# A change to a kernel

A Trainium2 kernel in raw Bass. Each change is traced through the code before it is run; then its result is given, and at the end why.

## The inputs

From the reference program:

~~~python
D_MODEL = 1024
BATCH = 1
SEQ = 512
DEPTH = 1
D_LRU = 1024
LRU_HEADS = 16
LRU_HEAD_DIM = D_LRU // LRU_HEADS
CONV_WIDTH = 4
LRU_C = 8.0
D_POOL = 512
POOL_WINDOWS = (2, 4, 8, 16)
POOL_GROUPS = len(POOL_WINDOWS)
POOL_GROUP_DIM = D_POOL // POOL_GROUPS
D_IN = 2 * D_LRU + D_POOL + 2 * D_MODEL
N_GROUPS = 4
EXPERTS_PER_GROUP = 8
N_EXPERTS = N_GROUPS * EXPERTS_PER_GROUP
TOP_K_EXPERT = 2
D_EXPERT = 512
EXPERT_BLOCK = 256
PLE_DIM = 256
EPS = 1e-6
kernel_name = "hybrid_rglru_pool_hmoe_ple"
_drawn_inputs = setup_inputs
def setup_inputs(seed: int = 0) -> dict:
    key = jax.random.key(seed)
    ks = jax.random.split(key, 32)
    L, D = DEPTH, D_MODEL
    nrm = lambda k, shape, scale: jax.random.normal(k, shape, jnp.float32) * scale
    a_lo, a_hi = 0.9 ** (1.0 / LRU_C), 0.999 ** (1.0 / LRU_C)
    a0 = jax.random.uniform(ks[9], (L, D_LRU), jnp.float32, a_lo, a_hi)
    return {
        "x": nrm(ks[0], (BATCH, SEQ, D), 1.0),
        "p": nrm(ks[1], (DEPTH, BATCH, SEQ, PLE_DIM), 1.0),
        "norm_mix_g": 1.0 + nrm(ks[2], (L, D), 0.05),
        "w_in": nrm(ks[3], (L, D, D_IN), D ** -0.5),
        "conv_w": nrm(ks[4], (L, CONV_WIDTH, D_LRU), CONV_WIDTH ** -0.5),
        "conv_b": nrm(ks[5], (L, D_LRU), 0.02),
        "w_rg": nrm(ks[6], (L, LRU_HEADS, LRU_HEAD_DIM, LRU_HEAD_DIM), LRU_HEAD_DIM ** -0.5),
        "b_rg": nrm(ks[7], (L, D_LRU), 0.02),
        "w_ig": nrm(ks[8], (L, LRU_HEADS, LRU_HEAD_DIM, LRU_HEAD_DIM), LRU_HEAD_DIM ** -0.5),
        "b_ig": nrm(ks[10], (L, D_LRU), 0.02),
        "lru_lambda": jnp.log(a0) - jnp.log1p(-a0),
        "w_pool": nrm(ks[11], (L, POOL_GROUPS, POOL_GROUP_DIM, POOL_GROUP_DIM), POOL_GROUP_DIM ** -0.5),
        "pool_scale": 1.0 + nrm(ks[12], (L, D_POOL), 0.05),
        "w_up_a": nrm(ks[13], (L, D_LRU, D), D_LRU ** -0.5),
        "w_up_b": nrm(ks[14], (L, D_POOL, D), D_POOL ** -0.5),
        "w_out": nrm(ks[15], (L, D, D), D ** -0.5),
        "norm_ffn_g": 1.0 + nrm(ks[16], (L, D), 0.05),
        "w_router_group": nrm(ks[17], (L, D, N_GROUPS), D ** -0.5),
        "b_router_group": nrm(ks[18], (L, N_GROUPS), 0.01),
        "w_router_expert": nrm(ks[19], (L, D, N_EXPERTS), D ** -0.5),
        "b_router_expert": nrm(ks[20], (L, N_EXPERTS), 0.01),
        "w_gate_e": nrm(ks[21], (L, N_EXPERTS, D, D_EXPERT), D ** -0.5),
        "w_up_e": nrm(ks[22], (L, N_EXPERTS, D, D_EXPERT), D ** -0.5),
        "w_down_e": nrm(ks[23], (L, N_EXPERTS, D_EXPERT, D), D_EXPERT ** -0.5),
        "norm_ple_g": 1.0 + nrm(ks[24], (L, D), 0.05),
        "w_ple": nrm(ks[25], (L, PLE_DIM, D), PLE_DIM ** -0.5),
        "w_ple_gate": nrm(ks[26], (L, D, D), D ** -0.5),
        "final_norm_g": 1.0 + nrm(ks[27], (D,), 0.05),
    }
def setup_inputs(seed=0):
    import zlib
    import numpy as np
    out = dict(_drawn_inputs(seed))
    spreads = {}
    factors = {'b_rg': 23.68,
     'b_ig': 17.827,
     'b_router_group': 3.137,
     'b_router_expert': 3.835,
     'norm_ple_g': 6.846}
    for name, (base, spread) in spreads.items():
        noise = np.random.default_rng([zlib.crc32(name.encode()), seed]).standard_normal(out[name].shape)
        drawn = base * np.exp(spread * noise) if base else spread * noise
        out[name] = __import__('jax').numpy.asarray(drawn.astype(out[name].dtype))
    for name, factor in factors.items():
        out[name] = (out[name] * factor).astype(out[name].dtype)
    return out
~~~

## The kernel

This version passes the check below. Parts that the changes do not touch are left out, as marked.

~~~python
from contextlib import ExitStack
import concourse.bass as bass
from concourse import mybir
ALU = mybir.AluOpType
ACT = mybir.ActivationFunctionType
AX = mybir.AxisListType
F32 = mybir.dt.float32
F32R = mybir.dt.float32r
BF16 = mybir.dt.bfloat16
I32 = mybir.dt.int32
U32 = mybir.dt.uint32
P = 128
# ... lines 13 to 18 left out
SLOT = 4096
LEAD = 9
C = 64
BIG = 1e30
def build(nc, x, p, norm_mix_g, w_in, conv_w, conv_b, w_rg, b_rg, w_ig, b_ig, lru_lambda, w_pool, pool_scale,
          w_up_a, w_up_b, w_out, norm_ffn_g, w_router_group, b_router_group, w_router_expert, b_router_expert,
          w_gate_e, w_up_e, w_down_e, norm_ple_g, w_ple, w_ple_gate, final_norm_g, out):
    _, S, D = x.shape
    TT = S // P
    KD = D // P
    NX = conv_w.shape[2] // P
    NB = w_up_b.shape[1] // P
    NG = b_router_group.shape[1]
    NE = b_router_expert.shape[1]
    PG = NE // NG
    FE = w_gate_e.shape[3]
    KF = FE // P
    KP = p.shape[3] // P
    NL = NG + NE
    HALF = D // 2
    FAR = 4096
    PAIRS = NE // 2
# ... lines 41 to 48 left out
    blocks = [("xa", 0, KD), ("xb", 0, KD), ("ya", 0, KD), ("ga", 0, KD), ("xa", 4, KD), ("gb", 0, KD), ("ya", 4, KD),
# ... lines 50 to 55 left out
    halves = [(n, h) for n, (_, _, kt) in enumerate(blocks) for h in range(kt // 4)]
    block_of = {}
    tiles = []
    for n, (kind, first, _) in enumerate(blocks):
# ... lines 60 to 66 left out
    with ctx:
# ... lines 68 to 121 left out
        def high_half(n, h):
# ... lines 123 to 125 left out
        def low_half(n, h):
# ... lines 127 to 135 left out
        def rows_high(i):
            return r2_r[:, i * D:(i + 1) * D].rearrange("p (k q) -> p k q", k=KD)
        def rows_low(i):
            return (r4_r[:, D:2 * D] if i == 0 else r1_r[:, (i - 1) * D:i * D]).rearrange("p (k q) -> p k q", k=KD)
        def h1_by_k(i):
            return h1[:, i, :].rearrange("p (q k) -> p k q", k=KD)
        h1_whole = ring[:, 0, :].rearrange("p (i d) -> p i d", i=TT)
        pick = sb("pick", [P, TT, TEAM, C], F32R)
        hT = sb("hT", [P, KF, 2 * C])
# ... lines 145 to 156 left out
        before = sb("before", [P, P], BF16)
# ... lines 158 to 168 left out
        lg = sb("lg", [P, TT, NL])
        gain_col = sb("gain_col", [P, KD])
        ple_gain_col = sb("ple_gain_col", [P, KD])
        g4 = sb("g4", [P, 4, TT, NG])
        t4 = sb("t4", [P, 12, TT])
        def by_expert(at):
            return at.rearrange("p (i e) -> p i e", i=TT)
        el = by_expert(sig[:, 0:TT * NE])
# ... lines 177 to 188 left out
        factor = sb("factor", [P, PAIRS, 2])
        bank = [ctx.enter_context(nc.psum_tensor(f"bank{b}", [P, 512], F32)) for b in range(8)]
# ... lines 191 to 199 left out
        first_half_used = sem("first_half_used")
# ... lines 201 to 219 left out
        high_ready = sem("high_ready")
        low_ready = {"pool": sem("pool_low_ready"), "vector": sem("vector_low_ready")}
        ut_low = sem("ut_low")
        tile_done = sem("tile_done")
# ... lines 224 to 253 left out
        merged_low_ready = sem("merged_low_ready")
        h1_ready = sem("h1_ready")
        wrt_ready = sem("wrt_ready")
        rows_psum = sem("rows_psum")
# ... lines 258 to 262 left out
        scores_psum = sem("scores_psum")
        scores_ready = sem("scores_ready")
# ... lines 265 to 273 left out
        rows_high_ready = sem("rows_high_ready")
        rows_low_ready = sem("rows_low_ready")
# ... lines 276 to 324 left out
        bank_read = {"xa": conv_done, "xb": xb_copied, "ya": ya_used, "ga": gate_a_ready, "ua": up_a_used,
                     "gb": gate_b_ready, "ub": up_b_used, "out": h1_ready}
        def split_high(act, n, h):
            act.wait_ge(half_in[n % 2][h], 16 * sum(1 for m, g in halves if m <= n and m % 2 == n % 2 and g == h))
            nc.scalar.activation(high_half(n, h), whole_half(n, h), ACT.Copy).then_inc(high_ready, 1)
        def split_low(eng, api, n, h):
            eng.wait_ge(high_ready, halves.index((n, h)) + 1)
            api.tensor_tensor(low_half(n, h), whole_half(n, h), high_half(n, h),
                              ALU.subtract).then_inc(low_ready[low_engine[n, h]], 1)
        gate_steps = [(h, slice(k, k + KD // 2)) for h in range(2) for k in (0, KD // 2)]
        def gate_low(dve, step):
            h, ks = gate_steps[step]
            dve.wait_ge(pg_high_ready, step + 1)
            for k in range(ks.start, ks.stop):
                ins = nc.vector.scalar_tensor_tensor(out=gate_part("low", h)[:, k, :], in0=gate_part("whole", h)[:, k, :],
# ... lines 340 to 349 stand in the diff
        def wslot(n, k):
            return expert_slots[n % LEAD].rearrange("p (k f) -> p k f", k=k)
        wple = ring[:, 2, 0:KP * D].rearrange("p (k n) -> p k n", k=KP)
        p_rows = ring[:, 2, KP * D:KP * D + TT * KP * P].rearrange("p (i n) -> p i n", i=TT)
        pT = ring[:, 2, KP * D + TT * KP * P:KP * D + 2 * TT * KP * P].rearrange("p (k t) -> p k t", k=KP)
        def y_back(i, k):
            at = (2 * (i % 2) + k) * D
            return ring[:, 7 - 4 * (i // 2), at:at + D]
# ... lines 358 to 366 left out
        def gate_part(kind, h):
            of = {"whole": (ring[:, 5, :], r3[:, :])[h], "low": (slot_r[5], r3_r)[h][:, :], "high": slot_r[6 - 6 * h][:, :]}[kind]
# ... lines 369 to 377 left out
        def _(sp):
# ... lines 379 to 389 left out
            def load_part(n, first, last, landed_):
                which, e = loads[n]
                src = (w_gate_e, w_up_e, w_down_e)[which][0, e].rearrange("(p k) n -> p (k n)", p=P)
                part = slice(first * SLOT // 4, last * SLOT // 4)
                sp.dma_start(expert_slots[n % LEAD][:, part], src[:, part]).then_inc(landed_, 16)
            def small_loads():
# ... lines 396 to 402 left out
                for w, src in enumerate((w_rg, w_ig)):
# ... lines 404 to 407 left out
                sp.dma_start(wrt[:, :, 0:NG], w_router_group[0].rearrange("(p k) n -> p k n", p=P)).then_inc(lru_in, 16)
                sp.dma_start(gain_col[:, :], norm_ffn_g[0].rearrange("(p k) -> p k", p=P)).then_inc(lru_in, 16)
                sp.dma_start(ple_gain_col[:, :], norm_ple_g[0].rearrange("(p k) -> p k", p=P)).then_inc(lru_in, 16)
                sp.dma_start(wrt[:, :, NG:NL], w_router_expert[0].rearrange("(p k) n -> p k n", p=P)).then_inc(lru_in, 16)
                sp.dma_start(brt[:, 0:NG], b_router_group[0].partition_broadcast(P)).then_inc(lru_in, 16)
                sp.dma_start(brt[:, NG:NL], b_router_expert[0].partition_broadcast(P)).then_inc(lru_in, 16)
            for n, h in halves:
# ... lines 415 to 417 left out
                if n >= 2:
                    sp.wait_ge(tile_done, 4 * (n - 1))
# ... lines 420 to 426 left out
            for n in range(1, LEFT_LAST.start):
                sp.wait_ge(tile_done, 4 * (FIRST_OUT if n < 3 else FIRST_OUT + 1))
                load_expert(n)
            sp.wait_ge(first_half_used, 1)
            for n in LEFT_LAST:
                load_part(n, 0, 2, slot_full[n])
            sp.wait_ge(tile_done, 4 * len(blocks))
# ... lines 434 to 503 left out
            for q in range(2 * TT - 1):
                i, h = (q // 2, q % 2) if q < 2 * TT - 2 else (TT - 1, 1)
                part = slice(h * HALF, (h + 1) * HALF)
                sp.wait_ge(final_ready, q + 1)
                sp.dma_start(out[0, i * P:(i + 1) * P, part], result(i)[:, part]).then_inc(stored, 16)
            sp.wait_ge(stored, 16 * 2 * TT)
        @block.gpsimd
        def _(pool):
            steps = 0
            def after(ins):
                nonlocal steps
                steps += 1
                ins.then_inc(pool_step, 1)
                pool.wait_ge(pool_step, steps)
# ... lines 518 to 522 left out
            nc.gpsimd.affine_select(out=ident[:, :], in_=ident[:, :], compare_op=ALU.not_equal, fill=1.0, base=0,
# ... lines 524 to 539 left out
            after(nc.gpsimd.affine_select(out=fold[:, :], in_=fold[:, :], compare_op=ALU.not_equal, fill=1.0, base=0,
                                          pattern=[[-1, NL]], channel_multiplier=1))
            nc.gpsimd.affine_select(out=fold[:, :], in_=fold[:, :], compare_op=ALU.not_equal, fill=1.0, base=-64,
                                    pattern=[[-1, NL]], channel_multiplier=1).then_inc(fold_ready, 1)
            def low(n):
# ... lines 545 to 547 left out
            low(0)
            low(1)
            pool.wait_ge(prm_ready, 2)
            for g, w in enumerate(WINDOWS):
                if g == 3:
                    low(4)
                pool.wait_ge(xb_copied, g + 1)
                src, b, s = xbp[:, g, :], 0, 1
                while s < w:
                    dst = wsum[:, b, :]
                    after(nc.gpsimd.tensor_tensor(dst[:, PAD:W], src[:, PAD:W], src[:, PAD - s:W - s], ALU.add))
                    src, b, s = dst, 1 - b, 2 * s
                dst = wsum[:, b, :]
                after(nc.gpsimd.tensor_scalar(dst[:, PAD:W], src[:, PAD:W], 1.0 / w, None, ALU.mult))
                after(nc.gpsimd.tensor_tensor(dst[:, PAD:PAD + w], src[:, PAD:PAD + w], rcount[:, 0:w], ALU.mult))
                nc.gpsimd.tensor_tensor(xbp[:, g, PAD:W], dst[:, PAD:W], xbp[:, g, PAD:W],
# ... lines 564 to 569 stand in the diff
            last_row = pool.to_reg(2 * S - 1)
            def release_row(n0, m):
                pool.wait_ge(scattered[m % 2], n0 * 8 + 16 * (m // 2 + 1))
                pool.sem_inc(row_free, 1)
            with pool.Fori(0, rounds) as r:
                n0 = pool.snap(r * PAIRS)
                for m in range(PAIRS):
                    pool.wait_ge(y_stored, n0 * 2 + (2 * m + 4))
# ... lines 578 to 586 left out
        def _(act):
            steps = 0
            def after(ins):
                nonlocal steps
                steps += 1
                ins.then_inc(act_chain, 1)
                act.wait_ge(act_chain, steps)
# ... lines 594 to 598 left out
            def copy_transposed(q, dst, banks):
                i, h = q // 2, q % 2
                act.wait_ge(ut_psum, q + 1)
                dst_k = dst[:, 4 * h:4 * h + 4, (i % TT) * P:(i % TT + 1) * P]
                nc.scalar.activation(dst_k, bank[banks[q % 4]][:, :].rearrange("p (k t) -> p k t", k=4),
                                     ACT.Copy).then_inc(ut_ready, 1)
# ... lines 605 to 619 left out
            nc.scalar.activation(diag_high, diag, ACT.Copy).then_inc(diag_high_ready, 1)
            split_high(act, 1, 0)
            def conv_tap(c):
                t = position["xa", c]
                act.wait_ge(tile_done, t + 1)
# ... lines 625 to 629 left out
            def xc_split(c):
# ... lines 631 to 633 left out
                nc.scalar.activation(xc_high(c), xc[:, c % 4, :], ACT.Copy).then_inc(xc_high_ready, 1)
# ... lines 635 to 647 left out
            def pool_copy(g):
                t = position["xb", g]
                act.wait_ge(tile_done, t + 1)
                nc.scalar.activation(xbp[:, g, PAD:W], bank[t % 4][:, :], ACT.Copy).then_inc(xb_copied, 1)
            def gelu(c):
                t = position["ya", c]
                b = c % 2
                act.wait_ge(tile_done, t + 1)
# ... lines 656 to 660 left out
            def ha_split(c):
# ... lines 662 to 664 left out
                nc.scalar.activation(ha_high(c), ha[:, c, :], ACT.Copy).then_inc(ha_high_ready, 1)
            def pool_scaled(g):
                act.wait_ge(mixed, g + 1)
                nc.scalar.activation(hb_high[:, g, :], bank[4 + g][:, :], ACT.Copy,
                                     scale=prm[:, 8 * NX + g:8 * NX + g + 1]).then_inc(hb_ready, 1)
            def merge_gate(kind, j):
                t = position[kind, j]
                act.wait_ge(tile_done, t + 1)
# ... lines 673 to 680 left out
            def merged_split(j):
                act.wait_ge(merged_sum, j + 1)
                nc.scalar.activation(merged_high[:, j, :], merged[:, j, :], ACT.Copy).then_inc(merged_high_ready, 1)
            for t, (kind, c) in enumerate(tiles):
                n = t // 4
                if t >= 1 and tiles[t - 1][0] == "xa":
                    xc_split(tiles[t - 1][1])
# ... lines 688 to 691 left out
                elif t >= 1 and (n + 1, t % 4) in halves:
# ... lines 693 to 709 left out
                if t >= LAG and tiles[t - LAG][0] == "xa":
                    lru_gates(tiles[t - LAG][1])
            def row_norm(i):
                after(nc.scalar.activation(junk[:, :], h1[:, i, :], ACT.Square, accum_out=ssq[:, TT + i:TT + i + 1]))
                nc.scalar.activation(std[:, TT + i:TT + i + 1], ssq[:, TT + i:TT + i + 1], ACT.Sqrt, bias=eps[:, 0:1],
                                     scale=1.0 / D).then_inc(row_std_done, 1)
            def copy_row_half(i, h):
                act.wait_ge(rows_psum, 2 * i + h + 1)
                if i >= 2:
                    act.wait_ge(scores_psum, i - 1)
                nc.scalar.activation(h1T(i)[:, 4 * h:4 * h + 4, :],
                                     bank[4 + (2 * i + h) % 3][:, :].rearrange("p (k t) -> p k t", k=4),
                                     ACT.Copy).then_inc(rows_ready, 1)
            def row_high(i):
                nc.scalar.activation(rows_high(i), h1_by_k(i), ACT.Copy).then_inc(rows_high_ready, 1)
# ... lines 725 to 744 stand in the diff
            act.wait_ge(ediff_ready, 1)
            nc.scalar.activation(t4[:, 7, :], t4[:, 6, :], ACT.Exp).then_inc(eexp_ready, 1)
            def copy_xT(at, k):
                act.wait_ge(xT_psum, at + (k // 2 + 1))
                nc.scalar.activation(xT(k), bank[4 + k // 2][:, k % 2 * TEAM * C:(k % 2 + 1) * TEAM * C], ACT.Copy,
                                     scale=gain_col[:, k:k + 1]).then_inc(xT_ready, 1)
            def sigmoid(n0, m):
# ... lines 752 to 755 left out
                nc.scalar.activation(sig[:, :], bank[2][:, :], ACT.Sigmoid, scale=factor[:, m, 1:2]).then_inc(sig_ready, 1)
            def scale_y(n0, m):
                act.wait_ge(y_psum, n0 + (m + 1))
                act.wait_ge(row_free, n0 + (m + 1))
                nc.scalar.activation(yrow(m)[:, HALF:D], y_bank(m, 1)[:, :], ACT.Copy, scale=factor[:, m, 0:1]).then_inc(y_stored, 1)
# ... lines 761 to 779 left out
            def gate_high(step):
                h, ks = gate_steps[step]
                act.wait_ge(pg_in[step], 16)
                for k in range(ks.start, ks.stop):
                    ins = nc.scalar.activation(gate_part("high", h)[:, k, :], gate_part("whole", h)[:, k, :], ACT.Copy,
                                               scale=ple_gain_col[:, k:k + 1])
                ins.then_inc(pg_high_ready, 1)
            def copy_ple(q):
                act.wait_ge(ple_psum, q + 1)
                nc.scalar.activation(ple[:, q // 2, (q % 2) * HALF:(q % 2 + 1) * HALF], ple_bank(q)[:, :],
                                     ACT.Copy).then_inc(ple_ready, 1)
            act.wait_ge(pT_psum, 1)
            nc.scalar.activation(pT[:, 0, :], bank[6][:, :], ACT.Copy).then_inc(pT0_ready, 1)
# ... lines 793 to 859 left out
        def _(dve):
            v = nc.vector
            steps = 0
            def after(ins):
                nonlocal steps
                steps += 1
                ins.then_inc(dve_chain, 1)
                dve.wait_ge(dve_chain, steps)
# ... lines 868 to 872 left out
            def uT_split(q, high=uT_high, low=uT_low):
                i, h = q // 2 % TT, q % 2
                dve.wait_ge(ut_ready, q + 1)
                part = slice(4 * h, 4 * h + 4), slice(i * P, (i + 1) * P)
                v.tensor_tensor(low[:, part[0], part[1]], bank[4 + q % 4][:, :].rearrange("p (k t) -> p k t", k=4),
                                high[:, part[0], part[1]], ALU.subtract).then_inc(ut_low, 1)
# ... lines 879 to 905 left out
            v.scalar_tensor_tensor(out=decay[:, :], in0=spt[:, 5, :], scalar=-LRU_C, in1=spt[:, 2, :],
                                   op0=ALU.mult, op1=ALU.add).then_inc(decay_ready, 1)
# ... lines 908 to 910 left out
            v.tensor_tensor(diag_low, diag, diag_high, ALU.subtract).then_inc(diag_low_ready, 1)
# ... lines 912 to 922 left out
            def xc_split(c):
# ... lines 924 to 926 left out
                v.tensor_tensor(xc_low(c), xc[:, c % 4, :], xc_high(c), ALU.subtract).then_inc(xc_low_ready, 1)
            def lru(c, meanwhile=None):
# ... lines 929 to 931 left out
                v.tensor_scalar(q, t, -1.0, 1.0, ALU.mult, ALU.add).then_inc(sqrt_free, 1)
# ... lines 933 to 936 left out
                after(v.tensor_scalar(a, q, 2.0, -1.0, ALU.mult, ALU.add))
# ... lines 938 to 941 left out
                v.tensor_tensor_scan(ha[:, c, :], a, t, 0.0, ALU.mult, ALU.add).then_inc(scan_done, 1)
            def gelu(c):
# ... lines 944 to 946 left out
                after(v.tensor_scalar(w, w, GELU_CUBIC, 1.0, ALU.mult, ALU.add))
# ... lines 948 to 953 left out
            def ha_split(c):
                dve.wait_ge(ha_high_ready, c + 1)
                v.tensor_tensor(ha_low[:, c, :], ha[:, c, :], ha_high(c), ALU.subtract).then_inc(ha_low_ready, 1)
            def pool_split(g):
                dve.wait_ge(hb_ready, g + 1)
                v.scalar_tensor_tensor(out=hb_low[:, g, :], in0=bank[4 + g][:, :],
                                       scalar=prm[:, 8 * NX + g:8 * NX + g + 1], in1=hb_high[:, g, :], op0=ALU.mult,
                                       op1=ALU.subtract).then_inc(hb_low_ready, 1)
            def merge_up(kind, j):
                t = position[kind, j]
                dve.wait_ge(tile_done, t + 1)
# ... lines 965 to 967 left out
                else:
# ... lines 969 to 971 left out
                    v.tensor_tensor(merged[:, j, :], merged[:, j, :], gate_a(j), ALU.add).then_inc(merged_sum, 1)
            def merged_split(j):
                dve.wait_ge(merged_high_ready, j + 1)
                v.tensor_tensor(merged_low[:, j, :], merged[:, j, :], merged_high[:, j, :],
                                ALU.subtract).then_inc(merged_low_ready, 1)
            def residual(q):
                t, h, i = position["out", q], q // TT, q % TT
                dve.wait_ge(tile_done, t + 1)
                dve.wait_ge(x_back[i], 16)
                res = h1[:, i, h * HALF:(h + 1) * HALF]
                v.tensor_tensor(res, res, bank[t % 4][:, :], ALU.add).then_inc(h1_ready, 1)
            def row_rstd(i):
                dve.wait_ge(row_std_done, i + 1)
# ... lines 985 to 1009 stand in the diff
                first_max(el[:, at, :], NE, t4[:, 4, at], t4[:, 5, at], cand[:, at, :], oh2[:, at, :])
                v.tensor_tensor(routed_bf[:, at, :], oh1[:, at, :], oh2[:, at, :], ALU.add).then_inc(routed_ready, 1)
                v.tensor_tensor(routed[:, at, :], oh1[:, at, :], oh2[:, at, :], ALU.add).then_inc(routed_ready, 1)
            def find_places(half):
                at = slice(2 * half, 2 * half + 2)
                dve.wait_ge(places_psum, half + 1)
                dve.wait_ge(routed_ready, 2 * half + 2)
                after(v.scalar_tensor_tensor(out=cand[:, at, :],
                                             in0=bank[2][:, 2 * half * NE:2 * (half + 1) * NE].rearrange("p (i e) -> p i e", i=2),
                                             scalar=1.0, in1=routed[:, at, :], op0=ALU.add, op1=ALU.mult))
                after(v.tensor_scalar(place[:, 0:NE, at].rearrange("p e i -> p i e"), cand[:, at, :], -1.0, None, ALU.add))
                make_pick(0, at)
            def make_pick(team, at=slice(0, TT)):
                n = at.stop - at.start
                where = place[:, TEAM * team:TEAM * (team + 1), at].rearrange("p e i -> p i e")
                v.tensor_tensor(pick[:, at, :, :], iota[:, :].unsqueeze(1).unsqueeze(1).to_broadcast([P, n, TEAM, C]),
                                where.unsqueeze(3).to_broadcast([P, n, TEAM, C]), ALU.is_equal).then_inc(pick_ready, 1)
            for t, (kind, c) in enumerate(tiles):
                n = t // 4
                if t >= 1 and tiles[t - 1][0] == "ua":
                    merged_split(tiles[t - 1][1])
# ... lines 1031 to 1040 left out
                if t >= LAG and tiles[t - LAG][0] == "xa":
                    lru(tiles[t - LAG][1], c if kind == "xa" else None)
# ... lines 1043 to 1045 left out
                    for d in range(2):
                        pool_split(2 * (t % 4) + d)
                if n == FIRST_UP:
                    for d in range(2):
                        ha_split(2 * (t % 4) + d)
                if kind in ("ua", "ub"):
                    merge_up(kind, c)
                if ("ua", 0) == (kind, c):
# ... lines 1054 to 1082 stand in the diff
            after(v.tensor_reduce(t4[:, 8, :], g4[:, 3, :, :], AX.X, ALU.add))
            dve.wait_ge(eexp_ready, 1)
            after(v.tensor_scalar(t4[:, 9, :], t4[:, 7, :], 1.0, None, ALU.add))
            after(v.tensor_tensor(t4[:, 9, :], t4[:, 9, :], t4[:, 8, :], ALU.mult))
            after(v.reciprocal(t4[:, 10, :], t4[:, 9, :]))
            after(v.tensor_tensor(t4[:, 11, :], t4[:, 10, :], t4[:, 7, :], ALU.mult))
            v.tensor_copy(info[:, :, :, 2], rstd[:, TT:2 * TT].unsqueeze(1).to_broadcast([P, NE, TT])).then_inc(info_made, 1)
            info_row = info[:, 0:NE, :, 0].rearrange("p e i -> p i e")
            info_gate = info[:, 0:NE, :, 1].rearrange("p e i -> p i e")
            after(v.tensor_tensor(cand[:, :, :], oh1[:, :, :], bc(t4[:, 10, :], NE), ALU.mult))
            after(v.tensor_tensor(el[:, :, :], oh2[:, :, :], bc(t4[:, 11, :], NE), ALU.mult))
            v.tensor_tensor(info_gate, cand[:, :, :], el[:, :, :], ALU.add).then_inc(info_made, 1)
            v.scalar_tensor_tensor(out=info_row, in0=oh2[:, :, :], scalar=float(S), in1=bc(token[:, :], NE),
                                   op0=ALU.mult, op1=ALU.add).then_inc(info_made, 1)
            def take_info(n0, m):
                dve.wait_ge(info_psum, n0 + (m // 2 * 2 + 2))
                got = bank[5][:, m % 2 * 4:m % 2 * 4 + 3]
                v.tensor_copy(factor[:, m, :], got[:, 1:3]).then_inc(factor_ready, 1)
                v.tensor_scalar(row_i[:, m:m + 1], got[:, 0:1], row_base[:, 0:1], None, ALU.add).then_inc(row_ready, 1)
            def make_hidden(n0, m):
                dve.wait_ge(sig_ready, n0 + (m + 1))
                v.scalar_tensor_tensor(out=sig[:, :], in0=bank[2][:, :], scalar=factor[:, m, 1:2], in1=sig[:, :], op0=ALU.mult,
# ... lines 1105 to 1107 left out
                v.scalar_tensor_tensor(out=sig[:, :], in0=bank[3][:, :], scalar=factor[:, m, 1:2], in1=sig[:, :], op0=ALU.mult,
                                       op1=ALU.mult).then_inc(hidden_ready, 1)
            def scale_y(n0, m):
                dve.wait_ge(y_psum, n0 + (m + 1))
                dve.wait_ge(row_free, n0 + (m + 1))
                v.tensor_scalar(yrow(m)[:, 0:HALF], y_bank(m, 0)[:, :], factor[:, m, 0:1], None, ALU.mult).then_inc(y_stored, 1)
# ... lines 1114 to 1116 left out
            def restore(n0, i):
                dve.wait_ge(gate_up_psum, n0 + PAIRS)
                v.tensor_tensor(h1_whole[:, i, :].rearrange("p (q k) -> p k q", k=KD), rows_high(i), rows_low(i),
                                ALU.add).then_inc(h1_restored, 1)
# ... lines 1121 to 1123 left out
            with dve.Fori(0, rounds) as r:
                n0 = dve.snap(r * PAIRS)
                for team in range(TEAMS):
                    take_info(n0, 2 * team)
                    take_info(n0, 2 * team + 1)
                    if team == TEAMS - 1:
                        v.tensor_scalar(place[:, :, :], place[:, :, :], -float(C), None, ALU.add).then_inc(next_round, 1)
# ... lines 1131 to 1177 left out
            for q, (i, col0, width) in enumerate(gate_parts):
# ... lines 1179 to 1182 left out
                v.tensor_tensor(h1[:, i, cols], h1[:, i, cols], psig[:, q % 2, 0:width], ALU.add).then_inc(h3_ready, 1)
                if q == TT - 1:
                    dve.wait_ge(half_square, TT)
                    v.tensor_scalar(rstd[:, 0:TT], ssq[:, 3 * TT:4 * TT], 1.0 / D, EPS, ALU.mult,
                                    ALU.add).then_inc(half_bias, 1)
                    dve.wait_ge(h3_ready, TT)
                    v.tensor_tensor(weighted, h1[:, i, 0:HALF], final_gain[:, 0:HALF], ALU.mult).then_inc(weighted_ready, 1)
                if q == LAST - 1:
                    dve.wait_ge(half_square, TT + 1)
                    dve.wait_ge(half_bias, 1)
                    v.scalar_tensor_tensor(out=rstd[:, i:i + 1], in0=ssq[:, TT:TT + 1], scalar=1.0 / D, in1=rstd[:, i:i + 1],
                                           op0=ALU.mult, op1=ALU.add).then_inc(half_bias, 1)
                elif q >= TT:
# ... lines 1196 to 1203 left out
                    for g in range(2):
                        if (q, g) == (LAST, 0):
                            continue
                        part = slice(g * HALF, (g + 1) * HALF)
                        v.scalar_tensor_tensor(out=result(i)[:, part], in0=h1[:, i, part], scalar=rstd[:, n:n + 1],
                                               in1=final_gain[:, part], op0=ALU.mult, op1=ALU.mult).then_inc(final_ready, 1)
        @block.tensor
        def _(pe):
            def mm(*a, **k):
                return nc.tensor.matmul(*a, **k)
# ... lines 1214 to 1224 left out
            def warm_up(products):
                for _ in range(products):
                    nc.tensor.transpose(bank[2][:, 0:P], ident[:, :], ident[:, :])
            def keep_busy(products):
                for _ in range(products):
                    mm(bank[3][:, 0:P], ones[:, :], before[:, :], start=True, stop=True)
# ... lines 1231 to 1238 left out
            def lru_gates(c):
# ... lines 1240 to 1244 left out
                for w in range(2):
                    dst = bank[4 + 2 * (c % 2) + w][:, :]
                    mm(dst, diag_high[:, c, w, :], xc_high(c), start=True, stop=False)
                    mm(dst, diag_low[:, c, w, :], xc_high(c), start=False, stop=False)
                    ins = mm(dst, diag_high[:, c, w, :], xc_low(c), start=False, stop=True)
                ins.then_inc(gates_psum, 1)
            def mix(g):
# ... lines 1252 to 1254 left out
                mm(bank[4 + g][:, :], wpool[:, g, :], xbp[:, g, PAD:W], start=True, stop=True).then_inc(mixed, 1)
# ... lines 1256 to 1259 left out
            moving = {"xa": of_u, "xb": of_u, "ya": of_u, "ga": of_u, "gb": of_u, "ua": (ha_high, by_k(ha_low)), "ub": of_hb,
                      "out": of_merged}
            def transpose_h1(i):
                pe.wait_ge(h1_ready, TT + i + 1)
                for h in range(2):
                    q = 2 * i + h
                    if q >= 3:
                        pe.wait_ge(rows_ready, q - 2)
                    for k in range(4):
                        ins = nc.tensor.transpose(bank[4 + q % 3][:, k * P:(k + 1) * P],
                                                  h1[:, i, :].rearrange("p (q k) -> p k q", k=KD)[:, 4 * h + k, :], ident[:, :])
                    ins.then_inc(rows_psum, 1)
            def scores(i):
                if i == 0:
                    pe.wait_ge(wrt_ready, 1)
                    pe.wait_ge(scores_cleared, 1)
                pe.wait_ge(rows_ready, min(2 * i + 2, 2 * TT - 1))
                for k in range(KD):
                    if (i, k) == (TT - 1, KD // 2):
                        pe.wait_ge(last_rows_ready, 1)
                    ins = mm(bank[0][k % 2 * 64:k % 2 * 64 + NL, i * P:(i + 1) * P], wrt[:, k, :], h1T(i)[:, k, :],
                             start=(k < 2), stop=(k >= KD - 2))
                ins.then_inc(scores_psum, 1)
            def logits(i):
                if i == 0:
                    pe.wait_ge(fold_ready, 1)
                pe.wait_ge(scores_ready, i + 1)
                mm(bank[7 if i < 2 else 1][:, i * 64:i * 64 + NL], scoresT(i), fold[0:64 + NL, :],
                   start=True, stop=True).then_inc(logits_psum, 1)
            def places(half):
                pe.wait_ge(routed_ready, 2 * half + 1)
                for i in range(2 * half, 2 * half + 2):
                    dst = bank[2][:, i * NE:(i + 1) * NE]
                    ins = mm(dst, before[:, :], routed_bf[:, i, :], start=True, stop=(i == 0))
                    for j in range(i):
                        ins = mm(dst, ones[:, :], routed_bf[:, j, :], start=False, stop=(j == i - 1))
                if half == 1:
# ... lines 1297 to 1347 stand in the diff
                             part(i)[:, k, :],
                             pick[:, i, :, :].rearrange("p e c -> p (e c)"), start=flags["start"] and part is rows_high,
                             stop=flags["stop"] and part is rows_low)
                return ins
            def gather():
                for k in range(KD):
                    for i in range(TT):
# ... lines 1355 to 1357 left out
            def gather_info(m):
                for i in range(TT):
                    for e in (2 * m, 2 * m + 1):
                        ins = mm(bank[5][e % 2 * C:(e % 2 + 1) * C, m % 2 * 4:m % 2 * 4 + 3], pick[:, i, e % TEAM, :].bitcast(F32),
# ... lines 1362 to 1366 left out
            def gate_or_up(r, n0, m, which, midway=None):
# ... lines 1368 to 1374 left out
                for k in range(KD):
                    if which == 0 and m % 2 == 0:
                        pe.wait_ge(xT_ready, n0 * 4 + (4 * m + k + 1))
                    for e in experts:
                        w = wslot(load_of[which, e], KD)
                        ins = mm(bank[2 + which][e % 2 * C:(e % 2 + 1) * C, :], xT(k)[:, e % TEAM * C:(e % TEAM + 1) * C], w[:, k, :],
# ... lines 1381 to 1386 left out
            def down(r, n0, m):
# ... lines 1388 to 1394 left out
                for k in range(KF):
# ... lines 1396 to 1400 left out
                    for h in range(2):
                        for e in experts:
                            ins = mm(y_bank(m, h)[e % 2 * C:(e % 2 + 1) * C, :], hidden_T(m)[:, k, e % 2 * C:(e % 2 + 1) * C],
# ... lines 1404 to 1411 left out
            def team_info(n0, team):
                pe.wait_ge(xT_ready, n0 * 4 + (KD * team + KD))
                pe.wait_ge(row_ready, n0 + 2 * team)
                gather_info(2 * team)
                gather_info(2 * team + 1)
            def gather_next(r, n0, team):
                pe.wait_ge(pick_ready, r * TEAMS + (team + 3))
# ... lines 1419 to 1436 stand in the diff
            pe.wait_ge(rows_high_ready, TT)
            pe.wait_ge(rows_low_ready, TT - 1)
            for k in range(KD):
                gather_k(bank[4 + k // 2], k, TT - 2, start=False, stop=False)
                gather_k(bank[4 + k // 2], k, TT - 1, (rows_high,), start=False, stop=False)
            pe.wait_ge(rows_low_ready, TT)
            for k in range(KD):
                ins = gather_k(bank[4 + k // 2], k, TT - 1, (rows_low,), start=False, stop=(k % 2 == 1))
# ... lines 1445 to 1489 left out
            def transpose_h2(i):
                pe.wait_ge(h2_ready, i + 1)
                for h in range(2):
# ... lines 1493 to 1495 left out
                    for k in range(4):
                        ins = nc.tensor.transpose(bank[4 + q % 4][:, k * P:(k + 1) * P], h1_by_k(i)[:, 4 * h + k, :], ident[:, :])
# ... lines 1498 to 1506 left out
            def ple_gate(q):
                i, col0, width = gate_parts[q]
                h, at = col0 // HALF, slice(col0 % HALF, col0 % HALF + width)
                dst = gate_bank(q)[:, 0:width]
# ... lines 1511 to 1516 left out
                for g in range(2):
                    ks = range(g * KD // 2, (g + 1) * KD // 2)
                    for low in range(2):
                        if (g, low) == (0, 1) and q < TT - 1:
                            transpose_h2(q + 1)
                        if i == 0:
                            pe.wait_ge((pg_high_ready, pg_low_ready)[low], 2 * h + g + 1)
# ... lines 1524 to 1566 left out
~~~

## The check

Each version is built for the chip and then run in the instruction-level simulator with its race detector on. The run must end, and the outputs must be finite and agree with the reference within bounds. A version can fail by a data race, a semaphore race, a deadlock, NaN or inf, wrong values, a read of memory that it has not written, or a refusal by the build. The simulator fills memory that was never written with NaN and refuses most reads of bytes that still belong to an earlier tile. The race detector takes semaphore waits and drains, with what follows from them, as order. Queue order serves between TensorE's matmuls and transposes, except in the row-tile case below; on another engine it does not order a compute instruction's write after an earlier compute instruction's read, whatever the distance. It also counts as data races, when nothing orders them, two engines on one PSUM bank and 32-partition quadrant, reads included; two matmuls from different row tiles of one tiling mode into one bank and quadrant; and two Pool instructions in which different Q7 cores both read or both write the same 16 partitions, the cores being counted from each operand's start partition. A wait on an engine's compute instruction covers its earlier compute instructions. Most reads of SBUF or PSUM bytes last written under another tensor's name are refused, padding included.

## Change 1, to the kernel above

~~~diff
--- before.py
+++ after.py
@@ -340,10 +340,6 @@
                                                      scalar=ple_gain_col[:, k:k + 1], in1=gate_part("high", h)[:, k, :],
                                                      op0=ALU.mult, op1=ALU.subtract)
             ins.then_inc(pg_low_ready, 1)
-        def rows_split(dve, i):
-            dve.wait_ge(rows_high_ready, i + 1)
-            dve.wait_ge(rows_psum, 2 * i)
-            nc.vector.tensor_tensor(rows_low(i), h1_by_k(i), rows_high(i), ALU.subtract).then_inc(rows_low_ready, 1)
         def lows_at(n, h):
             at = [x for x in halves if low_engine[x] == low_engine[n, h]]
             return low_ready[low_engine[n, h]], at.index((n, h)) + 1
@@ -564,6 +560,12 @@
                                         ALU.subtract).then_inc(pooled, 1)
                 pool.wait_ge(pooled, g + 1)
             low(5)
+            for i in range(TT):
+                pool.wait_ge(rows_high_ready, i + 1)
+                if i >= 1:
+                    pool.wait_ge(rows_low_ready, i)
+                    pool.wait_ge(rows_psum, 2 * i)
+                nc.gpsimd.tensor_tensor(rows_low(i), h1_by_k(i), rows_high(i), ALU.subtract).then_inc(rows_low_ready, 1)
             pool.wait_ge(rounds_ready, 1)
             rounds = pool.value_load(rounds_i[0:1, 0:1], min_val=1, max_val=S // C)
             pool.sem_inc(row_free, 2)
@@ -725,20 +727,25 @@
             def copy_scores(i):
                 act.wait_ge(scores_psum, i + 1)
                 nc.scalar.activation(scoresT(i), bank[0][0:64 + NL, i * P:(i + 1) * P], ACT.Copy).then_inc(scores_ready, 1)
-            for i in range(TT - 1):
+            for i in range(2):
                 act.wait_ge(h1_ready, TT + i + 1)
                 row_norm(i)
-                if i > 0:
-                    row_high(i)
+                if i == 1:
+                    copy_scores(0)
                 copy_row_half(i, 0)
                 copy_row_half(i, 1)
-                if i == 0:
-                    row_high(i)
-                copy_scores(i)
+                row_high(i)
+            copy_scores(1)
+            act.wait_ge(h1_ready, 2 * TT - 1)
+            row_norm(TT - 2)
+            copy_row_half(TT - 2, 0)
+            copy_row_half(TT - 2, 1)
             copy_row_half(TT - 1, 0)
             act.wait_ge(h1_ready, 2 * TT)
             row_norm(TT - 1)
+            copy_scores(TT - 2)
             copy_scores(TT - 1)
+            row_high(TT - 2)
             row_high(TT - 1)
             act.wait_ge(gdiff_ready, 1)
             nc.scalar.activation(g4[:, 3, :, :], g4[:, 0, :, :], ACT.Exp).then_inc(gexp_ready, 1)
@@ -985,25 +992,27 @@
                 after(v.reciprocal(rstd[:, TT + i:TT + i + 1], std[:, TT + i:TT + i + 1]))
             def bc(ap, n):
                 return ap.unsqueeze(2).to_broadcast([P, ap.shape[1], n])
-            def first_max(scores, n, best, index, cands, onehot):
+            def first_max(scores, n, best, index, cands, onehot, compare=ALU.is_equal):
                 after(v.tensor_reduce(best, scores, AX.X, ALU.max))
                 after(v.tensor_tensor(cands, scores, bc(best, n), ALU.is_equal))
                 after(v.scalar_tensor_tensor(out=cands, in0=cands, scalar=-float(C),
                                              in1=iota[:, 0:n].unsqueeze(1).to_broadcast([P, scores.shape[1], n]),
                                              op0=ALU.mult, op1=ALU.add))
                 after(v.tensor_reduce(index, cands, AX.X, ALU.min))
-                after(v.tensor_tensor(onehot, cands, bc(index, n), ALU.is_equal))
+                after(v.tensor_tensor(onehot, cands, bc(index, n), compare))
             def route(half):
                 at = slice(2 * half, 2 * half + 2)
                 dve.wait_ge(logits_psum, 2 * half + 2)
                 for i in range(2 * half, 2 * half + 2):
                     after(v.scalar_tensor_tensor(out=lg[:, i, :], in0=bank[7 - 6 * half][:, i * 64:i * 64 + NL],
                                                  scalar=rstd[:, TT + i:TT + i + 1], in1=brt[:, :], op0=ALU.mult, op1=ALU.add))
-                first_max(lg[:, at, 0:NG], NG, t4[:, 0, at], t4[:, 1, at], g4[:, 1, at, :], g4[:, 2, at, :])
-                el_g = el[:, at, :].rearrange("p i (g e) -> p i g e", g=NG)
-                after(v.tensor_scalar(g4[:, 1, at, :], g4[:, 2, at, :], 2 * BIG, -BIG, ALU.mult, ALU.add))
-                after(v.tensor_tensor(el_g, lg[:, at, NG:NL].rearrange("p i (g e) -> p i g e", g=NG),
-                                      g4[:, 1, at, :].unsqueeze(3).to_broadcast([P, 2, NG, PG]), ALU.min))
+                first_max(lg[:, at, 0:NG], NG, t4[:, 0, at], t4[:, 1, at], g4[:, 1, at, :], g4[:, 2, at, :], ALU.not_equal)
+                for i in range(2 * half, 2 * half + 2):
+                    ins = v.scalar_tensor_tensor(out=el[:, i, :].rearrange("p (g e) -> p g e", g=NG),
+                                                 in0=g4[:, 2, i, :].unsqueeze(2).to_broadcast([P, NG, PG]), scalar=-2 * BIG,
+                                                 in1=lg[:, i, NG:NL].rearrange("p (g e) -> p g e", g=NG),
+                                                 op0=ALU.mult, op1=ALU.add)
+                after(ins)
                 first_max(el[:, at, :], NE, t4[:, 2, at], t4[:, 3, at], cand[:, at, :], oh1[:, at, :])
                 after(v.scalar_tensor_tensor(out=el[:, at, :], in0=oh1[:, at, :], scalar=-2 * BIG, in1=el[:, at, :],
                                              op0=ALU.mult, op1=ALU.add))
@@ -1054,29 +1063,26 @@
                     dve.wait_ge(lru_in, 16 * 11)
                     v.tensor_tensor(wrt[:, :, :], wrt[:, :, :], gain_col[:, :].unsqueeze(2).to_broadcast([P, KD, NL]),
                                     ALU.mult).then_inc(wrt_ready, 1)
-                if ("out", c) == (kind, 2 * TT - 1):
-                    route(0)
                 if kind == "out":
-                    if TT < c < 2 * TT - 1:
-                        rows_split(dve, c - TT - 1)
+                    if c == 2 * TT - 2:
+                        row_rstd(0)
+                        row_rstd(1)
+                        route(0)
                     residual(c)
                     if c == TT:
                         dve.wait_ge(h1_ready, TT + 1)
                         v.memset(bank[0][32:64, :], 0.0).then_inc(scores_cleared, 1)
-                    if c > TT:
-                        row_rstd(c - TT - 1)
-            find_places(0)
             dve.wait_ge(rows_psum, 2 * TT)
             dve.wait_ge(scores_psum, TT - 2)
             v.tensor_copy(h1T(TT - 1)[:, 4:8, :],
                           bank[4 + (2 * TT - 1) % 3][:, :].rearrange("p (k t) -> p k t", k=4)).then_inc(last_rows_ready, 1)
-            rows_split(dve, TT - 2)
+            find_places(0)
+            row_rstd(TT - 2)
             row_rstd(TT - 1)
             route(1)
             v.tensor_tensor(g4[:, 0, :, :], lg[:, :, 0:NG], bc(t4[:, 0, :], NG), ALU.subtract).then_inc(gdiff_ready, 1)
             v.tensor_tensor(t4[:, 6, :], t4[:, 4, :], t4[:, 2, :], ALU.subtract).then_inc(ediff_ready, 1)
             find_places(1)
-            rows_split(dve, TT - 1)
             after(v.tensor_reduce(t4[:, 0, 0:1], bank[2][:, 4 * NE:5 * NE], AX.X, ALU.max))
             v.tensor_scalar(rounds_i[:, :], t4[:, 0, 0:1], 1.0 / C, 0.5 - 0.5 / C, ALU.mult, ALU.add).then_inc(rounds_ready, 1)
             dve.wait_ge(gexp_ready, 1)
@@ -1297,51 +1303,67 @@
                     for i in range(TT):
                         ins = mm(bank[2][:, 4 * NE:5 * NE], ones[:, :], routed_bf[:, i, :], start=(i == 0), stop=(i == TT - 1))
                 ins.then_inc(places_psum, 1)
-            for t, (kind, c) in enumerate(tiles):
+            def bank_free(t):
+                read_kind, read_c = tiles[t - 4]
+                pe.wait_ge(bank_read[read_kind], read_c + 1)
+            def products(t, g):
+                kind, c = tiles[t]
                 n = block_of[kind, c]
-                k_tiles = blocks[n][2]
-                dst = bank[t % 4][:, :]
+                for part in ("high", "low"):
+                    for k in range(4 * g, 4 * g + 4):
+                        if t % 4 == 0 and k % 4 == 0:
+                            if part == "high":
+                                pe.wait_ge(high_ready, halves.index((n, g)) + 1)
+                            else:
+                                pe.wait_ge(*lows_at(n, g))
+                        if (kind, c, part) == ("out", 0, "high"):
+                            pe.wait_ge(merged_low_ready, k + 1)
+                        w = (high_half if part == "high" else low_half)(n, g)[:, k % 4, :]
+                        for factor, x_ in enumerate(moving[kind][0:2 if part == "high" else 1]):
+                            flags = dict(start=(k == 0 and part == "high" and factor == 0),
+                                         stop=(k == blocks[n][2] - 1 and part == "low"))
+                            if kind == "out":
+                                ins = mm(bank[t % 4][:, :], x_(k)[:, (c % TT) * P:(c % TT + 1) * P], w, **flags)
+                            else:
+                                ins = mm(bank[t % 4][:, :], w[:, (t % 4) * P:(t % 4 + 1) * P], x_(k), **flags)
+                return ins
+            LAST_BLOCK = len(tiles) - TT
+            for t, (kind, c) in enumerate(tiles[:LAST_BLOCK]):
                 if t == 3:
                     pe.wait_ge(prm_ready, 1)
                 if t >= 4:
-                    read_kind, read_c = tiles[t - 4]
-                    pe.wait_ge(bank_read[read_kind], read_c + 1)
+                    bank_free(t)
                 if (kind, c) == ("ua", 0):
                     pe.wait_ge(ha_low_ready, NX)
                 if (kind, c) == ("ub", 0):
                     pe.wait_ge(hb_low_ready, NB)
-                for g in range(k_tiles // 4):
-                    for part in ("high", "low"):
-                        for k in range(4 * g, 4 * g + 4):
-                            if t % 4 == 0 and k % 4 == 0:
-                                if part == "high":
-                                    pe.wait_ge(high_ready, halves.index((n, g)) + 1)
-                                else:
-                                    pe.wait_ge(*lows_at(n, g))
-                            if kind == "out" and c > TT and (part, k) == ("high", 4):
-                                transpose_h1(c - TT - 1)
-                            if kind == "out" and c > TT and (part, k) == ("low", 4):
-                                scores(c - TT - 1)
-                            if (kind, c, part) == ("out", 0, "high"):
-                                pe.wait_ge(merged_low_ready, k + 1)
-                            w = (high_half if part == "high" else low_half)(n, g)[:, k % 4, :]
-                            for factor, x_ in enumerate(moving[kind][0:2 if part == "high" else 1]):
-                                flags = dict(start=(k == 0 and part == "high" and factor == 0),
-                                             stop=(k == k_tiles - 1 and part == "low"))
-                                if kind == "out":
-                                    ins = mm(dst, x_(k)[:, (c % TT) * P:(c % TT + 1) * P], w, **flags)
-                                else:
-                                    ins = mm(dst, w[:, (t % 4) * P:(t % 4 + 1) * P], x_(k), **flags)
-                    if (kind, c, g) == ("out", 2 * TT - 1, 0):
-                        ins.then_inc(first_half_used, 1)
+                for g in range(blocks[t // 4][2] // 4):
+                    ins = products(t, g)
                 ins.then_inc(tile_done, 1)
-                if kind == "out" and c > TT:
-                    logits(c - TT - 1)
                 if t >= LAG and tiles[t - LAG][0] == "xa":
                     lru_gates(tiles[t - LAG][1])
                 if t // 4 == FIRST_MERGE and t % 4 < 2:
                     mix(2 * (t % 4))
                     mix(2 * (t % 4) + 1)
+            row0, row1, row2, row3 = range(LAST_BLOCK, LAST_BLOCK + TT)
+            bank_free(row0)
+            products(row0, 0)
+            products(row0, 1).then_inc(tile_done, 1)
+            bank_free(row1)
+            products(row1, 0)
+            transpose_h1(0)
+            products(row1, 1).then_inc(tile_done, 1)
+            scores(0)
+            bank_free(row2)
+            products(row2, 0)
+            transpose_h1(1)
+            bank_free(row3)
+            products(row3, 0).then_inc(first_half_used, 1)
+            scores(1)
+            logits(0)
+            logits(1)
+            products(row2, 1).then_inc(tile_done, 1)
+            products(row3, 1).then_inc(tile_done, 1)
             def gather_k(dst, k, i, parts=(rows_high, rows_low), **flags):
                 for part in parts:
                     ins = mm(dst[:, k % 2 * TEAM * C:(k % 2 + 1) * TEAM * C],
@@ -1419,18 +1441,21 @@
                 pe.wait_ge(row_ready, n0 + (2 * team + 2))
                 gather()
             pe.wait_ge(const_ready, 7)
+            transpose_h1(TT - 2)
             places(0)
             transpose_h1(TT - 1)
-            keep_busy(6)
+            scores(TT - 2)
             scores(TT - 1)
+            logits(TT - 2)
             logits(TT - 1)
+            keep_busy(4)
             pe.wait_ge(pick_ready, 1)
             pe.wait_ge(rows_high_ready, 2)
             pe.wait_ge(rows_low_ready, 2)
             for k in range(KD):
                 for i in range(2):
                     gather_k(bank[4 + k // 2], k, i, start=(i == 0 and k % 2 == 0), stop=False)
-            keep_busy(14)
+            keep_busy(4)
             places(1)
             keep_busy(12)
             pe.wait_ge(pick_ready, 2)
~~~

### Trace

1. The diff, hunk by hunk.
- Hunks 1, 2: `rows_split` leaves VectorE. Pool computes `rows_low(i)` behind `rows_high_ready`, `rows_low_ready` and `rows_psum`.
- Hunk 3: ScalarE order of `row_norm`, `copy_row_half`, `row_high`, `copy_scores` changes (banks 4-6, bank 0).
- Hunk 4: `first_max` gains `compare`. The group mask becomes `not_equal`, and `el` is built per row tile.
- Hunk 5: VectorE moves `row_rstd`, `route(0)` and `find_places(0)`.
- Hunks 6, 7: TensorE's last four tiles are written by hand and interleaved with transposes, scores, logits and places (banks 0-7).

Numbers: TT=4, KD=8, NL=36, NE=32. The "out" tiles are c=0..7, four per block. Row0..row3 are c=4..7, and by `t // 4` they use banks 0..3.

2. Routing arithmetic. `g4[:, 2]` is now 1 for groups not chosen, so `el = mask*(-2e30) + lg` equals lg in the chosen group and about -2e30 elsewhere. Masking the first winner adds -2e30, which stays finite. The second maximum lies among the 7 other experts of the group. Operand views are [P,4,8], all SBUF from partition 0. `after(ins)` on the second instruction covers the first. The printed later reads use `g4[:, 3]` and `g4[:, 0]`, not `g4[:, 2]`. The values agree with the old form.

3. Deadlock? TensorE order: row0 (tile_done), row1 g0, transpose_h1(0), row1 g1, scores(0), row2 g0, transpose_h1(1), row3 g0, scores(1), logits(0), logits(1), row2 g1, row3 g1.
- transpose_h1(0) needs h1_ready 5, from residual(4) after row0.
- scores(0) needs `scores_cleared` (memset after residual(4)) and rows_ready 2. ScalarE gives rows_ready 2 after row_norm(0).
- ScalarE i=1 needs h1_ready 6, from residual(5) after row1's tile_done, which precedes scores(0).
- transpose_h1(1), q=3, needs rows_ready 1. scores(1) needs rows_ready 4. logits(1) needs scores_ready 2, from `copy_scores(1)`.
- VectorE at c=6 runs row_rstd(0), row_rstd(1), then route(0), which needs logits_psum 2. TensorE reaches it with bank_free(row2) = h1_ready 3 and bank_free(row3) = h1_ready 4, both already given.
- transpose_h1(2) needs h1_ready 7. places(0) needs routed_ready 1. transpose_h1(3) needs h1_ready 8 and rows_ready 4 and 5.
- scores(2) needs rows_ready 6. scores(3) needs rows_ready 7 and `last_rows_ready`, whose VectorE copy needs rows_psum 8 and scores_psum 2.

Each wait has its producer earlier in the chain, so no cycle forms. tile_done increments still come in the order row0..row3.

4. Bank 0, `copy_scores` against `scores`. Does ScalarE read bank 0 while TensorE writes it?
- copy_scores(0) precedes copy_row_half(1, ·), and scores(1) waits for rows_ready 4, which covers it.
- copy_scores(1) precedes copy_row_half(2, ·), and scores(2) waits for rows_ready 6.
- scores(3) follows scores(2) and waits only for rows_ready 7 and last_rows_ready. ScalarE's order is copy_row_half(3,0) (rows_ready 7), row_norm(3), copy_scores(2), copy_scores(3).
- `copy_scores(2)` waits `scores_psum, i + 1` = 3, which scores(2) posts. It then reads `bank[0][0:100, 256:384]`.
- scores(3) writes `bank[0][0:36]` and `[64:100]`, columns 384:512, in quadrants 0-3 of the same bank.
- Nothing scores(3) waits on follows copy_scores(2): rows_ready 7 is posted before it, and last_rows_ready rests on rows_psum 8 and scores_psum 2. In the other direction, copy_scores(2) does not wait for scores_psum 4.
- In the old code copy_scores(2) stood inside the loop, ahead of copy_row_half(3,0), so rows_ready 7 ordered it.

The Trainium skill, page "PSUM — Partial Sum Buffer", says two engines on one bank and quadrant collide even at disjoint columns. This pair is a data race on every schedule.

5. Bank 1, logits. `logits(i)` writes bank 7 for i<2 and bank 1 for i≥2. Bank 1 held row1, read by residual(5). logits(2) follows transpose_h1(3), which waits for h1_ready 8, so it is ordered. route(1) waits for logits_psum 4.

Bank 7: route(0) reads it after logits_psum 2. The gather writes it after pick_ready 1, which VectorE posts later.

6. Bank 2, places(0). It overwrites row2's bank, read by residual(6). transpose_h1(2) now precedes it and waits for h1_ready 7, the increment of residual(6). find_places(0) reads bank 2 after places_psum 1, and places(1) follows the wait on pick_ready 1. Both directions are ordered.

7. Bank 3, `keep_busy(4)`. It writes row3's bank after transpose_h1(3)'s wait on h1_ready 8, which covers residual(7).

8. Banks 4-6, transposes against copies.
- q=0..7 use banks 4,5,6,4,5,6,4,5, and q≥3 waits rows_ready q-2, the copy of q-3.
- The VectorE copy reads bank 5 (q=7) after rows_psum 8. ScalarE's last read of bank 5 (q=4) is covered through rows_ready 5.
- The gather follows scores(3), which waited for both final copies.
- h1T reuse: copy_row_half(2, ·) waits for scores_psum 1, and row 3 waits for scores_psum 2. The h1T definition is left out.

9. Bank 0, memset and row0. residual(4) reads bank 0, the memset follows `wait_ge(h1_ready, TT + 1)`, and scores(0) waits for `scores_cleared`. The interleaved groups of row2 (bank 2) and row3 (bank 3) sit in their own banks, so `start=True` of scores and logits clears no open group. In scores(i), k=0 and k=1 start different quadrants and no earlier group is open.

10. Pool split. Operands are all SBUF from partition 0, so Pool touches no PSUM. Consecutive instructions are chained by `rows_low_ready, i`.
- `rows_high_ready` still counts rows 0,1,2,3 in order. row_high(2) follows the ScalarE wait on h1_ready 8.
- `rows_low(i)` writes r4_r and r1_r. The wait `rows_psum, 2 * i` equals the removed one, but TensorE's position at that count has moved. For i=1, rows_high_ready 2 implies rows_psum 4, which comes before row3 g0, row2 g1 and row3 g1.
- For i=0, row_high(0) writes r2_r while later "out" products still run. Which views share r1, r2 and r4 is left out.
- Whether the build accepts a float32r output on Pool is not shown. Pool already runs a subtract into `low_half` through `split_low`. The Trainium skill does not say more.

11. `row_rstd`. The waits on row_std_done 1..4 match the ScalarE order of row_norm(0..3). route(0) reads rstd columns 4 and 5 after `after(...)`, and route(1) reads columns 6 and 7 likewise. `first_half_used` now rides on row3 g0, still the last reader of half 0 in TensorE queue order.

12. Weighing. The deadlock walk, the routing arithmetic and banks 1-7 close. Bank 0 does not: `copy_scores(TT - 2)` on ScalarE and `scores(TT - 1)` on TensorE share bank and quadrants with no semaphore either way. That fault is certain from the printed lines. The possible aliasing of r1, r2 and r4, with nothing to order it, would also be a race. A build refusal of the Pool instruction is possible but unsupported. The forecast is a data race on PSUM bank 0.

Verdict before the run: it fails with a data race (chance of passing: 5 in 100).

### Result

The version failed with a data race.

~~~text
PsumBankConflict: PSUM bank conflict (core 0): Activation READ(bank0) and the earlier PE WRITE(bank0) both use PSUM bank 0, partitions 0-31, and nothing orders them: the earlier instruction is PE instruction #1515 and engine Activation is only synchronized with PE instructions through #1508.
Prior Instruction I-4415 :  PE Matmult out=[dt.float32@bank0_set+384:[[512, 36], [1, 128]]] in=[dt.float32@gain_set+768:[[1024, 128], [1, 128]], dt.float32@wrt_set+216:[[288, 128], [1, 36]]] start_tensor_calc=False stop_tensor_calc=True tile_size=(128, 64) tile_position=(0, 0) 
Current Instruction I-1127 : ACT Activation wait:S[scores_psum]>=3 out=[dt.float32@hT_set+128:[[512, 100], [1, 128]]] in=[dt.float32@bank0_set+256:[[512, 100], [1, 128]], 0, 1, 0] func=ActivationFunctionType.Copy  update:S[scores_ready]++1
~~~

## Trying a fix

Step 4 found it. The message's reader, at `bank0_set+256` after `scores_psum` 3, is `copy_scores(TT - 2)`; its writer, at `+384`, is `scores(TT - 1)`. With `logits(TT - 2)` between the two `scores` calls, its `scores_ready` wait orders the read before the write.

~~~diff
--- before.py
+++ after.py
@@ -1446,6 +1446,6 @@
             transpose_h1(TT - 1)
             scores(TT - 2)
+            logits(TT - 2)
             scores(TT - 1)
-            logits(TT - 2)
             logits(TT - 1)
             keep_busy(4)
~~~

`logits(TT - 2)` waits for `scores_ready` 3, which `copy_scores(TT - 2)` posts, so `scores(TT - 1)` writes bank 0 only after that read. The copy needs `rows_psum` 7, `h1_ready` 8 and `scores_psum` 3, all given earlier, so no cycle forms. Bank 1 is already free through `transpose_h1(TT - 1)`. The remaining risk is a later fault in left-out views, such as those of `r1_r` and `r4_r` that Pool now writes; their waits look sufficient. Chance of passing: 84 in 100.

The patched version passed the check.

The run confirms that the wait in `logits(TT - 2)` orders the two bank 0 accesses and that the check finds no further fault; the patched version was not run on a chip. The patch cures the fault. It gives up the back-to-back `scores` pair. A wait for `scores_ready` 3 ahead of `scores(TT - 1)` would also serve. "their waits look sufficient" guessed at left-out views.

## Why change 1 failed

By the message and the Trainium skill, page "PSUM — Partial Sum Buffer", two engines on one bank and quadrant need an order, disjoint columns included. Before the change two things gave it: `copy_scores(2)` stood ahead of `copy_row_half(TT - 1, 0)`, and `logits(2)` stood between the `scores` calls. By that page, overlap on a chip raises `PSUM_COLLISION`, status 1004, and the reader mostly gets wrong data (not run).

The trace in hindsight. The forecast was right. Step 4 decided it, and the lost cover by `rows_ready` 7 is borne out by the code; it left out that `logits(2)` before `scores(3)` had been a second cover. Step 1 named the wrong expression: the code takes the bank by `t % 4`, not by `t // 4`; the banks 0..3 that it gave for row0..row3 are right. Steps 8 and 10 named left-out lines: `h1T` and the sharing of r1, r2, r4. The patched version keeps the Pool split and those orders, so the build accepts the instruction and the detector reported no such race; that settles nothing about the chip.

To carry over. When two matmul groups into one PSUM bank and 32-partition quadrant, different columns included, or a read between them are moved, check that semaphore waits or drains, with what follows from them, order the first group's reader on another engine against the second group: for example, the reader waits for the second group's increment, or it posts, itself or through a later compute instruction of its engine, an increment that TensorE waits on, directly or through another engine's wait, ahead of the second group. A moved copy can lose the order it had through another semaphore posted later on its engine, and a matmul moved out from between the groups takes its wait with it.
